# A change to a kernel

A Trainium2 kernel in raw Bass. Each change is traced through the code before it is run; then its result is given, and at the end why.

## The inputs

From the reference program:

~~~python
D_MODEL = 1024
BATCH = 1
SEQ = 1024
DEPTH = 2
RET_HEADS = 4
RET_DK = 128
RET_DV = 256
RET_CHUNK = 128
RET_QK_W = RET_HEADS * RET_DK
RET_V_W = RET_HEADS * RET_DV
DN_HEADS = 8
DN_DK = 128
DN_DV = 128
DN_CHUNK = 64
DN_QK_W = DN_HEADS * DN_DK
DN_V_W = DN_HEADS * DN_DV
CONV_K = 4
CONV_W = 2 * DN_QK_W + DN_V_W
ROPE_BASE = 10000.0
EPS = 1e-6
SPLITS = (RET_QK_W, RET_QK_W, RET_V_W, RET_V_W,
          DN_QK_W, DN_QK_W, DN_V_W, DN_V_W, DN_HEADS, DN_HEADS,
          D_MODEL, D_MODEL)
IN_W = sum(SPLITS)
kernel_name = "hybrid_retention_gated_deltanet_parallel"
_drawn_inputs = setup_inputs
def setup_inputs(seed: int = 0) -> dict:
    key = jax.random.key(seed)
    ks = jax.random.split(key, 12)
    f32 = jnp.float32
    x = jax.random.normal(ks[0], (BATCH, SEQ, D_MODEL), f32)
    norm_gain = 1.0 + 0.02 * jax.random.normal(ks[1], (DEPTH, D_MODEL), f32)
    w_in = jax.random.normal(ks[2], (DEPTH, D_MODEL, IN_W), f32) * D_MODEL ** -0.5
    conv_w = jax.random.normal(ks[3], (DEPTH, CONV_K, CONV_W), f32) * CONV_K ** -0.5
    a_log = jnp.log(jax.random.uniform(ks[4], (DEPTH, DN_HEADS), f32, 1.0, 16.0))
    dt = jnp.exp(jax.random.uniform(ks[5], (DEPTH, DN_HEADS), f32, np.log(1e-3), np.log(1e-1)))
    dt_bias = dt + jnp.log(-jnp.expm1(-dt))
    dn_norm_gain = 1.0 + 0.02 * jax.random.normal(ks[6], (DEPTH, DN_DV), f32)
    w_up_ret = jax.random.normal(ks[7], (DEPTH, RET_V_W, D_MODEL), f32) * RET_V_W ** -0.5
    w_up_dn = jax.random.normal(ks[8], (DEPTH, DN_V_W, D_MODEL), f32) * DN_V_W ** -0.5
    w_out = jax.random.normal(ks[9], (DEPTH, D_MODEL, D_MODEL), f32) * D_MODEL ** -0.5
    final_gain = 1.0 + 0.02 * jax.random.normal(ks[10], (D_MODEL,), f32)
    return {"x": x, "norm_gain": norm_gain, "w_in": w_in, "conv_w": conv_w, "a_log": a_log,
            "dt_bias": dt_bias, "dn_norm_gain": dn_norm_gain, "w_up_ret": w_up_ret,
            "w_up_dn": w_up_dn, "w_out": w_out, "final_gain": final_gain}
def setup_inputs(seed=0):
    import zlib
    import numpy as np
    out = dict(_drawn_inputs(seed))
    spreads = {}
    factors = {'dn_norm_gain': 6.295, 'final_gain': 2.92}
    for name, (base, spread) in spreads.items():
        noise = np.random.default_rng([zlib.crc32(name.encode()), seed]).standard_normal(out[name].shape)
        drawn = base * np.exp(spread * noise) if base else spread * noise
        out[name] = __import__('jax').numpy.asarray(drawn.astype(out[name].dtype))
    for name, factor in factors.items():
        out[name] = (out[name] * factor).astype(out[name].dtype)
    return out
~~~

## The kernel

This version passes the check below. Parts that the changes do not touch are left out, as marked.

~~~python
from contextlib import ExitStack
import numpy as np
import concourse.bass as bass
from concourse import mybir
F32 = mybir.dt.float32
F32R = mybir.dt.float32r
ALU = mybir.AluOpType
ACT = mybir.ActivationFunctionType
P = 128
D_MODEL, SEQ, DEPTH = 1024, 1024, 2
KT = D_MODEL // P
HALF = 512
NHALF = SEQ // HALF
CPH = HALF // P
NCH = SEQ // P
RH, RDV = 4, 256
# ... lines 17 to 24 left out
BASE = 16
NB = P // BASE
LEVELS = [16, 32, 64]
NLV = len(LEVELS)
LVW = P // 2
STAGES = 6
LOW_POOL, LOW_VECTOR = (0, 2, 4, 6), (1, 3, 5, 7)
LVC = LVW + 2
# ... lines 33 to 45 left out
C_E = C_LV + (NLV - 1) * LVW
# ... lines 47 to 49 left out
ARENA = 29984
O_ALL_AT = 13312
HIGH_AT = O_ALL_AT + KT * SEQ
# ... lines 53 to 56 left out
        self.sem, self.per = handle, per
    def after(self, t, k):
        return t * self.per + (self.per + k)
def constants():
# ... lines 61 to 64 left out
    for s in LEVELS[:-1]:
        level = (row // (2 * s) == col // (2 * s)) & (row % (2 * s) < s) & (col % (2 * s) >= s)
        parts.append(level.reshape(P, P // (2 * s), 2, s)[:, :, 1, :].reshape(P, LVW))
# ... lines 68 to 71 left out
    ang = (np.arange(SEQ, dtype=np.float32)[:, None] * inv[None, :]).astype(np.float32).T
# ... lines 73 to 81 left out
    return {"masks": masks, "rope": rope.reshape(P, 2 * SEQ), "ret": ret.astype(np.float32)}
UNIT_BLOCKS = {"first": "QVDR", "even": "KZQ", "odd": "VDR", "even_last": ("Z", "rk", "rq"), "odd_last": ("rv0", "rv1")}
def unit_schedule(kind):
# ... lines 85 to 87 left out
    def at(n, *step):
        slots[n].append(step)
# ... lines 90 to 99 left out
    def begin(n, d, between=()):
        at(n, "gram", d)
        for step in between:
# ... lines 103 to 105 left out
        at(n + 2, "nl", d)
    if first:
        at(0, "gram", 0)
        at(0, "diag", 0)
        at(2, "gc")
        at(2, "split", 0)
        at(4, "rows")
        at(5, "keys", 0)
        at(8, "split", 1)
        at(9, "mask", 0)
        at(9, "dec", 0)
        at(10, "nl", 0)
        at(10, "low", 1)
        at(11, "kc")
        at(12, "kt")
        at(12, "vs")
        at(12, "start")
        at(14, "qt")
        at(17, "kq")
        at(20, "split", 2)
        at(21, "spread")
        at(21, "turn", 0)
        at(22, "low", 2)
        at(23, "level_v", 0)
        at(23, "mask", 1)
        at(23, "qe")
        at(25, "level_x", 0)
        at(25, "kq_decay")
        at(25, "mask_t", 1)
        at(26, "turn", 1)
        at(26, "level_v", 1)
        at(26, "dec", 1)
        at(26, "split", 3)
        at(28, "level_x", 1)
        at(29, "turn", 2)
        at(29, "level_v", 2)
        at(29, "low", 3)
        at(31, "level_x", 2)
# ... lines 144 to 150 left out
        at(5, "qe")
        at(7, "kq")
        solve, spread_at, vt = 3, 8, 19
    if kind != "odd_last":
        for k in range(BASE - 1):
            at(solve + k // 3, "solve", k)
        for n in range(NLV if not first else 0):
            if n == 0:
                at(spread_at, "spread")
            if n:
                at(spread_at + 1 + 3 * n, "turn", n)
                at(spread_at + 1 + 3 * n, "level_v", n)
                at(spread_at + 3 + 3 * n, "level_x", n)
            else:
                slots[spread_at + 1][0:0] = [("turn", 0), ("level_v", 0)]
                slots[spread_at + 3][0:0] = [("level_x", 0)]
        at(vt, "vt")
    if first:
        begin(25, 1)
    if kind != "first":
        at(14, "on")
    if kind == "even":
        at(11, "head_scalars")
    if kind in ("even", "odd"):
        at(12, "mask", 1)
        at(14, "dec", 1)
        begin(15, 1, ("ob",))
    def taps(i):
        return [("conv", i, k) for k in range(TAPS)] + [("tanh", i)]
    waiting = {"first": taps(1), "odd": taps(3), "odd_last": [("rope", 1, 1)]}.get(kind, [])
    out, pieces, ropes = [], 0, []
    def spread(n):
        nonlocal waiting
        silus = []
        while waiting and (n > 0 or waiting[0][0] in ("split", "z_silu")):
            x = waiting.pop(0)
            out.append(x)
            if x[0] == "tanh":
                silus.append(("silu", x[1]))
            elif x[0] not in ("split", "z_silu"):
                n -= 1
        waiting = silus + waiting
    for n, steps in enumerate(slots):
        out.extend(steps)
        ahead = []
        for _ in range(2):
# ... lines 197 to 230 left out
def build(nc, x, norm_gain, w_in, conv_w, a_log, dt_bias, dn_gain, w_up_ret, w_up_dn, w_out, final_gain,
          masks, rope, ret, out):
    ctx = ExitStack()
    with ctx:
        def sb(name, shape, dt=F32):
            return ctx.enter_context(nc.sbuf_tensor(name, shape, dt))
        def signal(name, per):
            s = Signal(ctx.enter_context(nc.semaphore(name)), per)
            signals.append(s)
            return s
# ... lines 241 to 243 left out
        act_hi = sb("act_hi", [P, KT, SEQ], F32R)
        act_lo = sb("act_lo", [P, KT, SEQ], F32R)
# ... lines 246 to 256 left out
        arena = sb("arena", [P, ARENA])
        ident, upper, ones = mk[:, C_ID:C_ID + P], mk[:, C_UP:C_UP + P], mk[:, C_ONE:C_ONE + P]
        def lower(ap, i):
            return ap.rearrange("p (g w s) -> p g w s", w=2, s=LEVELS[i])[:, :, 1, :]
        def bcast4(ap):
            return ap.unsqueeze(1).to_broadcast([P, CPH, P])
        place = {"at": 0}
        def plan(at=0):
            place["at"] = at
        o_all = nc.alloc_sbuf_tensor_at("o_all", [P, KT, SEQ], F32, offset=arena_at + 4 * O_ALL_AT)
        def ar(name, shape, dt=F32):
            n = int(np.prod(shape[1:]))
            a = place["at"]
            place["at"] = a + n
            assert place["at"] <= ARENA, (name, place)
            if dt is F32:
                v = arena[:, a:a + n]
# ... lines 274 to 280 left out
        raw = ar("raw", [P, 2, SEQ + 4])
        acc = ar("acc", [P, 2, HALF])
        th = ar("th", [P, 2, HALF])
        kqv_at = place["at"]
        kqv = ar("kqv", [P, 3, SEQ])
        gate_t = ar("gate_t", [P, 2, HALF])
        sq = ar("sq", [P, HALF])
        sz = ar("sz", [P, SEQ])
# ... lines 289 to 294 left out
        nl = decl
        on = gd
        kc, kd, vb, aT, qd, xT = ([ar(n, [P, CPH, P]) for _ in range(2)] for n in ("kc", "kd", "vb", "aT", "qd", "xT"))
        lb = ar("lb", [P, CPH, BASE * BASE])
        vv = ar("vv", [P, CPH, LVW])
        xs, xm = vv[:, 0, :].rearrange("p (c i) -> p c i", c=CPH), vv[:, 1, :].rearrange("p (c i) -> p c i", c=CPH)
        uu = ar("uu", [P, P])
        vn = ar("vn", [P, 2, P])
        state = ar("state", [P, 2, P])
        ky = ar("ky", [P, 6, CPH])
        nse, egl, qe = (ar(n, [P, 2, CPH]) for n in ("nse", "egl", "qe"))
        og = ar("og", [P, 3, CPH])
        qss = ar("qss", [P, CPH])
        assert place["at"] <= HIGH_AT, place
        plan(HIGH_AT)
        rope_t = ar("rope_t", [P, 2, SEQ])
        swap_at = place["at"]
        swap = ar("swap", [P, 2, HALF])
        rkq = ar("rkq", [P, 2, SEQ])
        xc = arena[:, place["at"] + SEQ:place["at"] + SEQ + CPH * LVW + 2]
        rvt_hi = ar("rvt_hi", [P, NCH, RDV], F32R)
        xc4 = xc[:, 0:CPH * LVW].rearrange("p (c t) -> p c t", c=CPH)
        rt_at = place["at"]
        rt1 = ar("rt1", [P, HALF])
        rt2 = ar("rt2", [P, HALF])
        rcon = ar("rcon", [P, 2 * P + 2])
        def parts(name, at):
            plan(at)
            hi = ar(f"{name}_hi", [P, CPH, P], F32R)
            lo_at = place["at"]
            whole = ar(name, [P, CPH, P])
            plan(lo_at)
            return whole, hi, ar(f"{name}_lo", [P, CPH, P], F32R)
        rqd, rqd_hi, rqd_lo = parts("rqd", rt_at)
        rsc, rsc_hi, rsc_lo = parts("rsc", swap_at)
        plan()
        rth = ar("rth", [P, 2, HALF])
        rsz = ar("rsz", [P, 2, SEQ])
        ron_at = place["at"]
        ron = ar("ron", [P, CPH, RDV])
        rkd, rkd_hi, rkd_lo = parts("rkd", ron_at)
        plan(kqv_at)
# ... lines 337 to 342 left out
        ret_end = place["at"]
# ... lines 344 to 347 left out
        o_hi = ar("o_hi", [P, KT, SEQ], F32R)
        place["at"] = max(place["at"], ret_end)
# ... lines 350 to 352 left out
        assert place["at"] <= O_ALL_AT, place
        plan(HIGH_AT)
        o_lo = ar("o_lo", [P, KT, SEQ], F32R)
        plan()
        ssq0, diag0 = (ar(n, [P, HALF]) for n in ("ssq0", "diag0"))
        plan(2 * SEQ)
        w_raw2 = ar("w_raw2", [P, KT, P])
        fg_row = ar("fg_row", [P, D_MODEL])
        plan(5 * SEQ + 8)
# ... lines 362 to 364 left out
        assert place["at"] <= KT * SEQ, place
        plan(KT * SEQ + 4 * HALF)
        hfull = ar("hfull", [P, HBUF, HALF])
        prow = arena[0:ROWS, place["at"]:place["at"] + P]
        place["at"] += P
        assert place["at"] <= O_ALL_AT, place
# ... lines 371 to 378 left out
        ba = arena[0:32, place["at"]:place["at"] + SEQ]
        place["at"] += SEQ
        btk = ar("btk", [P, NCH, 16])
        sp = ar("sp", [P, 4, NCH * DH])
        rows8 = arena[0:DH, place["at"]:place["at"] + SEQ]
        place["at"] += SEQ
        dense_ps = ctx.enter_context(nc.psum_tensor("dense_ps", [P, 2, HALF], F32))
        wk = [ctx.enter_context(nc.psum_tensor(f"work{n}", [P, HALF], F32)) for n in range(6)]
# ... lines 387 to 401 left out
        x_dram = nc.dram_tensor("x_scratch", [KT, P, SEQ], F32)
        gate_dram = nc.dram_tensor("gate_scratch", [2, KT, P, SEQ], F32)
        l_dram = nc.dram_tensor("l_scratch", [NB, CPH, BASE, BASE], F32)
        o_dram = nc.dram_tensor("o_scratch", [DH, P, SEQ], F32)
        row_dram = nc.dram_tensor("row_scratch", [DH, SEQ], F32)
# ... lines 407 to 434 left out
        b_st = signal("rows_stored", 16)
        raw_ok = signal("raw_ready", 6)
        conv_s = signal("conv_steps", 24)
        th_ok, zt_ok = signal("tanh_ready", 6), signal("z_tanh", 2)
        kqv_ok = signal("kqv_ready", 6)
        sz_ok = signal("z_silu_ready", 2)
        gt_ok = signal("gate_tanh_ready", 4)
        gt_st = [signal("gate_stored0", 32), signal("gate_stored1", 32)]
        row_in = signal("gc_row_loaded", 16)
        hs_ok = signal("head_scalars", 1)
        m_ok, dec_ok = signal("masked_gc", 2), signal("decay_ready", 2)
        egc_ok, egl_ok, qd_ok = signal("exp_gc_ready", 1), signal("exp_gc_last", 1), signal("q_dec_ready", 1)
        gram_ps, kt_ps, qt_ps = signal("gram_psum", 1), signal("k_tokens_psum", 1), signal("q_tokens_psum", 1)
        kq_ps, vt_ps = signal("kq_psum", 1), signal("v_tokens_psum", 1)
        ky_s, ky_p, vs_ok = signal("key_scalars", 6), signal("key_power", 1), signal("v_scale", 1)
        nl_ok, sv_s = signal("neg_l_ready", 1), signal("solve_steps", 2 * BASE - 2)
        l_st, l_in = signal("l_blocks_stored", 16 * NB), signal("l_blocks_loaded", 32)
        xs_ok = signal("solve_start_ready", 1)
        x_ok = signal("x_ready", NLV)
        v_ps, vv_ok = signal("level_v_psum", NLV), signal("level_v_ready", NLV)
        xp_ps, xt_ok = signal("level_x_psum", NLV), signal("xT_ready", NLV + 1)
        kc_ok, kd_ok, aT_ok, vb_ok = signal("k_kept", 1), signal("k_dec_ready", 1), signal("attnT_ready", 1), signal("vbeta_ready", 1)
        sq_ok, qe_s = signal("q_squares", 1), signal("q_norm_term", 2)
        ks_ps = [signal("k_state_psum0", CPH - 1), signal("k_state_psum1", CPH)]
        uu_ok = [signal("u_ready0", CPH - 1), signal("u_ready1", CPH)]
        xu_ps, vn_ok = signal("v_new_psum", CPH), signal("v_new_ready", CPH)
        st_ps, st_ok, o_ps = signal("state_psum", CPH), signal("state_ready", CPH), signal("o_psum", CPH)
        osq_ok, og_s, og_p, on_ok = signal("o_squares", 1), signal("o_norm_steps", 2), signal("o_power", 1), signal("o_normed", 1)
        ob_ps, ob_ok = signal("o_back_psum", 1), signal("o_ready", 1)
        o_st = [signal("o_stored0", 16), signal("o_stored1", 16)]
        rope_in = signal("rope_loaded", 16)
        rc_in = signal("ret_consts_loaded", 16)
        swap_ok = signal("swap_ready", 8)
        rrot, rpart = signal("rope_parts", 8), signal("rope_ready", 4)
        rv_ok, rth_ok, rsz_ok = signal("rv_ready", 4), signal("rz_tanh", 4), signal("rz_silu", 4)
        rtok_ps = signal("ret_tokens_psum", 2)
        rsc_ps, rvl_ok = signal("ret_scores_psum", 2), signal("ret_values_lo", 4)
        rop_ok, rhi_ok = signal("ret_operands", len(RET_OPERANDS)), signal("ret_operands_hi", len(RET_PARTS))
# ... lines 473 to 507 left out
        def w_src(t, what, col=0):
            return what[t, :, bass.ds(col, P)].rearrange("(k p) n -> p k n", p=P)
        @block.sync
        def _(eng):
# ... lines 512 to 550 left out
            for l in range(DEPTH):
# ... lines 552 to 568 left out
                def l_store(u, half):
                    t = (l * (2 * DH) + u)
                    eng.wait_ge(nl_ok.sem, nl_ok.after(t, 1))
                    eng.wait_ge(l_in.sem, l_in.after(t, 0))
                    for a in range(NB if u else NB // 2):
                        seg = slice(BASE * a, BASE * (a + 1))
                        eng.dma_start(l_dram[a].rearrange("c i k -> i c k"), nl[half][seg, :, seg]).then_inc(l_st.sem, 16)
# ... lines 576 to 647 left out
                if more:
                    layer_loads(n + NBLK, l + 1)
                    eng.wait_ge(xn_ok.sem, xn_ok.after(l * (NHALF * KT) + NHALF * KT - 1, 1))
                    eng.dma_start(x_dram[:, :, HALF:SEQ].rearrange("k p t -> p k t"), o_all[:, :, HALF:SEQ])\
# ... lines 652 to 677 left out
        def _(eng):
            for s in signals[0::5]:
                eng.sem_inc(s.sem, s.per)
            def turn(bank, blocks):
                for c, src in enumerate(blocks):
                    mm = eng.transpose(wk[bank][:, c * P:(c + 1) * P], src, ident)
                return mm
            def dense_pieces(g, slot, hi, lo, inc=1, ready=None, halves=range(NHALF), bank=None, order=None):
                for b in halves:
                    seg = slice(b * HALF, (b + 1) * HALF)
                    to = b if bank is None else bank
                    for k in range(KT):
# ... lines 690 to 700 left out
                        mm = eng.matmul(dense_ps[:, to, :], w_lo[:, slot, k, :], hi[:, k, seg],
                                        start=False, stop=(k == KT - 1))
                        if k == KT - 1:
                            mm.then_inc(dense_ok[to].sem, inc)
# ... lines 705 to 708 left out
            def v_pieces(g, h):
                hi, lo = v_weights(h)
                eng.wait_ge(w_lo_ok.sem, w_lo_ok.after(g + 1, 1))
                for i in range(NCH // 2):
                    eng.wait_ge(dense_free[i % 2].sem, dense_free[i % 2].after(g + i // 2, 0))
                    for a in range(2):
                        tok = slice((2 * i + a) * P, (2 * i + a + 1) * P)
                        dst = dense_ps[:, i % 2, a * RDV:(a + 1) * RDV]
                        for k in range(KT):
                            eng.matmul(dst, act_hi[:, k, tok], hi[:, k, :], start=(k == 0), stop=False)
                            eng.matmul(dst, act_lo[:, k, tok], hi[:, k, :], start=False, stop=False)
                            mm = eng.matmul(dst, act_hi[:, k, tok], lo[:, k, :], start=False, stop=(k == KT - 1))
                            if a == 1 and k == KT - 1:
                                mm.then_inc(dense_ok[i % 2].sem, 1)
                            if k % 2:
                                yield
            def gate_pieces(g, b, bank, order, ready):
# ... lines 726 to 728 left out
                for k in range(KT):
# ... lines 730 to 733 left out
                    mm = eng.matmul(dense_ps[0:16, bank, :], w_hi[:, BLK_BA % 2, k, 0:16], act_lo[:, k, seg],
                                    start=False, stop=(k == KT - 1))
                    if k == KT - 1:
                        mm.then_inc(dense_ok[bank].sem, 2)
                    yield
            def norm_tokens(t, b):
                eng.wait_ge(n_add.sem, n_add.after(2 * (t - 1) + b, KT))
                for c in range(CPH):
                    mm = eng.matmul(wk[2][:, 4 * b + c:4 * b + c + 1], ssq[b][:, c * P:(c + 1) * P], ones[:, 0:1],
                                    start=True, stop=True)
                mm.then_inc(n_ps.sem, 1)
# ... lines 745 to 752 left out
            def turn_out(i):
                if i == 0:
                    eng.wait_ge(xn_ok.sem, xn_ok.after((DEPTH - 1) * (NHALF * KT) + KT - 1, 1))
                for a in range(2):
                    if i >= 3:
                        eng.wait_ge(out_ok, 2 * (i - 3) + a + 1)
                    for c in range(4):
                        mm = turn_chunk(i, a, c)
                    mm.then_inc(out_ps, 1)
            def turn_early(i):
                eng.wait_ge(xn_ok.sem, xn_ok.after(DEPTH * NHALF * KT - 3, 1))
                for a in range(2):
                    eng.wait_ge(out_ok, 2 * (i - 3) + a + 1)
                    for c in range(4 - 2 * a):
                        mm = turn_chunk(i, a, c)
                    mm.then_inc(out_ps, 1)
# ... lines 769 to 772 left out
            def turn_late(i):
                eng.wait_ge(xn_ok.sem, xn_ok.after(DEPTH * NHALF * KT - 1, 1 + i - CPH))
                for c in range(3 if i < NCH - 1 else 0, 4):
                    mm = turn_chunk(i, 1, c)
                mm.then_inc(out_ps, 1)
            def last_pieces():
                g = n + BLK_OUT + NHALF * KT - 1
                for part in range(2):
                    to = 1 - part
                    seg = slice(HALF + part * HALF // 2, HALF + (part + 1) * HALF // 2)
                    dst = dense_ps[:, to, 0:HALF // 2]
# ... lines 784 to 788 left out
                    for k in range(KT):
                        w = g % 2
                        eng.matmul(dst, w_hi[:, w, k, :], act_hi[:, k, seg], start=(k == 0), stop=False)
                        eng.matmul(dst, w_hi[:, w, k, :], act_lo[:, k, seg], start=False, stop=False)
                        mm = eng.matmul(dst, w_lo[:, w, k, :], act_hi[:, k, seg], start=False, stop=(k == KT - 1))
                        if k == KT - 1:
                            mm.then_inc(dense_ok[to].sem, 1)
# ... lines 796 to 812 left out
            for l in range(DEPTH):
# ... lines 814 to 849 left out
                for c in range(NCH):
                    mm = eng.matmul(wk[1][:, 16 * c:16 * c + 16], ba[:, c * P:(c + 1) * P], mk[0:32, C_E:C_E + 16],
                                    start=True, stop=True)
                mm.then_inc(b_tokps.sem, 1)
                for _ in keys1:
                    pass
                def delta_unit(kind, h):
                    b = 0 if kind in ("even", "even_last") else 1
                    nb = 1 - b
# ... lines 859 to 873 left out
                    def ch(j, c):
                        return kqv[:, j, nb * HALF + c * P:nb * HALF + (c + 1) * P]
                    for step in unit_schedule(kind):
# ... lines 877 to 884 left out
                        elif what == "rows":
                            eng.wait_ge(b_act.sem, b_act.after(l, 7))
                            eng.wait_ge(b_dve.sem, b_dve.after(l, 8))
                            for c in range(NCH):
                                mm = eng.transpose(wk[c // 4][0:DH, (c % 4) * P:(c % 4 + 1) * P], small[:, 1, :, c], ident)
                            mm.then_inc(b_rowps.sem, 1)
                        elif what == "gram":
                            d = step[1]
                            half = (nb + d) % 2
                            eng.wait_ge(kqv_ok.sem, kqv_ok.after(hc if d else hn, 1 + half))
                            eng.wait_ge(nl_ok.sem, nl_ok.after(tn, 1 if d and t is not None else 0))
                            bank = 0 if d and t is None else 3
                            for c in range(CPH):
                                k_c = kqv[:, 0, half * HALF + c * P:half * HALF + (c + 1) * P]
                                mm = eng.matmul(wk[bank][:, c * P:(c + 1) * P], k_c, k_c, start=True, stop=True)
                            mm.then_inc(gram_ps.sem, 1)
# ... lines 901 to 903 left out
                        elif what == "qt":
                            eng.wait_ge(kqv_ok.sem, kqv_ok.after(hn, 3 + nb))
                            if t is not None:
                                eng.wait_ge(ob_ok.sem, ob_ok.after(t, 0))
                            turn(1 + nb, [ch(1, c) for c in range(CPH)]).then_inc(qt_ps.sem, 1)
                        elif what == "kq":
                            eng.wait_ge(kqv_ok.sem, kqv_ok.after(hn, 3 + nb))
                            eng.wait_ge(sq_ok.sem, sq_ok.after(tn, 1))
                            for c in range(CPH):
                                mm = eng.matmul(wk[1 + nb][:, c * P:(c + 1) * P], ch(0, c), ch(1, c), start=True, stop=True)
                            mm.then_inc(kq_ps.sem, 1)
                        elif what == "vt":
                            eng.wait_ge(kqv_ok.sem, kqv_ok.after(hn, 5 + nb))
                            if t is not None:
                                eng.wait_ge(st_ok.sem, st_ok.after(t, CPH))
                            else:
                                eng.wait_ge(nl_ok.sem, nl_ok.after(tn, 2))
                            turn(0, [ch(2, c) for c in range(CPH)]).then_inc(vt_ps.sem, 1)
                        elif what == "level_v":
                            i = step[1]
                            eng.wait_ge(xt_ok.sem, xt_ok.after(tn, i + 1))
                            if i == 0:
                                eng.wait_ge(nl_ok.sem, nl_ok.after(tn, 1))
                                eng.wait_ge(kd_ok.sem, kd_ok.after(tn, 1))
                            for c in range(CPH):
                                dst = slice(c * LVW, (c + 1) * LVW)
# ... lines 930 to 938 stand in the diff
                            i = step[1]
                            eng.wait_ge(x_ok.sem, x_ok.after(tn, i + 1))
                            eng.wait_ge(vv_ok.sem, vv_ok.after(tn, i + 1))
                            for c in range(CPH):
                                dst = slice(c * LVW, (c + 1) * LVW)
                                if i == 0:
                                    mm = eng.matmul(wk[5][0:LV0, dst], xx[0:LV0, c, 0:LV0], vv[0:LV0, c, :], start=True, stop=True)
                                elif i == 1:
                                    mm = eng.matmul(wk[5][0:LVC, dst], xc[0:LV0, c * LVW:c * LVW + LVC], vv[0:LV0, c, :], start=True, stop=True)
                                else:
                                    mm = eng.matmul(wk[5][0:LVC, dst], xx[0:LV0, c, 0:LVC], vv[0:LV0, c, :], start=True, stop=True)
                            mm.then_inc(xp_ps.sem, 1)
                        elif what == "ks":
                            c = step[1]
                            if b == 0 and c == 0:
                                continue
# ... lines 955 to 960 left out
                        elif what == "xu":
# ... lines 962 to 968 left out
                            eng.matmul(wk[0][:, P:2 * P], xT[b][:, c, :], u, start=True, stop=True).then_inc(xu_ps.sem, 1)
                        elif what == "so":
# ... lines 971 to 978 left out
                            dst = wk[1 + b][:, c * P:(c + 1) * P]
# ... lines 980 to 982 left out
                            if final:
                                eng.matmul(dst, qd[b][:, c, :], state[:, c % 2, :], start=True, stop=False)\
                                   .then_inc(st_ps.sem, 1)
                            elif not first:
                                eng.matmul(dst, qd[b][:, c, :], state[:, c % 2, :], start=True, stop=False)
                            eng.matmul(dst, aT[b][:, c, :], vn[:, c % 2, :], start=first, stop=True).then_inc(o_ps.sem, 1)
# ... lines 989 to 1006 left out
                def ret_head(h, last):
# ... lines 1008 to 1017 left out
                    for hf in range(NHALF):
# ... lines 1019 to 1030 left out
                        for c in range(CPH):
                            mm = eng.matmul(wk[1][:, c * P:(c + 1) * P], ch(rkq[:, 0, :], c), ch(rkq[:, 1, :], c),
                                            start=True, stop=True)
                        mm.then_inc(rsc_ps.sem, 1)
# ... lines 1035 to 1037 left out
                        for c in range(CPH):
# ... lines 1039 to 1044 left out
                            dst = wk[4 if c < 2 else 1][:, (c % 2) * RDV:(c % 2 + 1) * RDV]
                            if c == 0:
                                eng.wait_ge(rlo_ok.sem, rlo_ok.after(t, RET_PARTS[f"s{hf}"]))
                            mm = three(dst, (rsc_hi[:, c, :], rsc_lo[:, c, :]), (rvt_hi[:, cc, :], rvt_lo[:, cc, :]),
                                       True, cc == 0)
                            if cc:
                                eng.wait_ge(rlo_ok.sem, rlo_ok.after(t, RET_PARTS[f"state{cc}"]))
                                mm = three(dst, (rqd_hi[:, c, :], rqd_lo[:, c, :]),
                                           (rstate_hi[:, cc % 2, :], rstate_lo[:, cc % 2, :]), False, True)
                            mm.then_inc(ro_ps.sem, 1)
# ... lines 1055 to 1108 left out
            for part, k in last_pieces():
# ... lines 1110 to 1115 left out
                if part and k == 4:
                    for c in range(4):
                        mm = turn_chunk(7, 0, c)
                    mm.then_inc(out_ps, 1)
# ... lines 1120 to 1123 left out
        def _(eng):
# ... lines 1125 to 1135 left out
            def norm_hi(t, b, k):
                eng.wait_ge(n_full.sem, n_full.after(2 * t + b, k + 1))
                eng.activation(act_hi[:, k, b * HALF:(b + 1) * HALF], hfull[:, k % HBUF, :], ACT.Copy).then_inc(n_hi.sem, 1)
# ... lines 1139 to 1144 left out
            def token_tile(i, a):
                eng.wait_ge(xin_ps, 2 * i + a + 1)
                eng.activation(o_all[:, 4 * a:4 * a + 4, i * P:(i + 1) * P], chunks(2 * (i % 2) + a), ACT.Copy)\
# ... lines 1148 to 1167 left out
            for l in range(DEPTH):
                n = l * NBLK
                def raw_evac(g, t, i):
# ... lines 1171 to 1173 left out
                    eng.activation(raw[:, j % 2, 3 + b * HALF:3 + (b + 1) * HALF], dense_ps[:, b, :], ACT.Copy)\
# ... lines 1175 to 1177 left out
                def split_hi(g, slot):
# ... lines 1179 to 1181 left out
                    eng.activation(w_hi[:, slot, :, :], w_raw[:, :, :], ACT.Copy).then_inc(w_hi_ok.sem, 1)
# ... lines 1183 to 1186 left out
                def gates_evac(b):
                    eng.wait_ge(dense_ok[1 - b].sem, dense_ok[1 - b].after(n + b, 2))
                    eng.activation(ba[:, b * HALF:(b + 1) * HALF], dense_ps[0:32, 1 - b, :], ACT.Copy)\
# ... lines 1190 to 1212 left out
                def ret_swap(t, g, j, b):
                    eng.wait_ge(dense_ok[b].sem, dense_ok[b].after(g, 1))
                    eng.wait_ge(rrot.sem, rrot.after(t, 4 * j + 2 * b - 2))
                    for s in range(2):
                        eng.activation(swap[64 * s:64 * s + 64, b, :], dense_ps[64 - 64 * s:128 - 64 * s, b, :],
                                       ACT.Copy).then_inc(swap_ok.sem, 1)
                def ret_v(t, g, e, b):
# ... lines 1220 to 1222 left out
                    eng.activation(rvt_hi[:, two, :], dense_ps[:, b, :].rearrange("p (c d) -> p c d", c=2), ACT.Copy)\
                       .then_inc(rv_ok.sem, 1)
                def ret_hi(t, of, hi, whole):
                    eng.wait_ge(rop_ok.sem, rop_ok.after(t, RET_OPERANDS[of]))
                    eng.activation(hi[:, :, :], whole, ACT.Copy).then_inc(rhi_ok.sem, 1)
                raw_evac(n + 2, l * DH, 1)
                def delta_unit(kind, h):
                    b = 0 if kind in ("even", "even_last") else 1
                    nb = 1 - b
# ... lines 1232 to 1239 left out
                    for step in unit_schedule(kind):
                        what = step[0]
                        if what == "gc":
# ... lines 1243 to 1245 left out
                            eng.activation(small[:, 1, :, :], wk[4][:, 0:64].rearrange("p (c h) -> p h c", h=DH), ACT.Copy)\
# ... lines 1247 to 1251 left out
                            eng.activation(small[:, 4, :, :], small[:, 1, :, :], ACT.Copy, scale=-1.0).then_inc(b_act.sem, 1)
                        elif what == "rows":
                            eng.wait_ge(b_rowps.sem, b_rowps.after(l, 1))
                            eng.activation(rows8[:, HALF:SEQ], wk[1][0:DH, :], ACT.Copy).then_inc(b_rows.sem, 1)
                        elif what == "evac":
                            blk, of, half = step[1:]
                            gg = g + (g0 + blk)
                            if of in "KQV":
                                raw_evac(gg, hc, 2 * "KQV".index(of) + half)
                            elif of == "Z":
# ... lines 1262 to 1266 left out
                            elif of in "DR":
                                a = "DR".index(of)
# ... lines 1269 to 1282 left out
                            elif of in ("rk", "rq"):
                                ret_swap(l * RH, gg, ("rk", "rq").index(of), half)
                            else:
                                ret_v(l * RH, gg, int(of[2]), half)
# ... lines 1287 to 1291 left out
                        elif what == "dec":
                            w, wb = tn + step[1], (nb + step[1]) % 2
# ... lines 1294 to 1297 left out
                                                     bias=hs[:, 1, CPH * wb + c:CPH * wb + c + 1])
                            ins.then_inc(dec_ok.sem, 1)
                            eng.wait_ge(m_ok.sem, m_ok.after(w, 2))
                            for c in range(CPH):
                                ins = eng.activation(dect[:, c, :], dect[:, c, :], ACT.Exp,
                                                     bias=hs[:, 4, CPH * wb + c:CPH * wb + c + 1])
                            ins.then_inc(dec_ok.sem, 1)
                            eng.wait_ge(row_in.sem, row_in.after(w, 16))
                            eng.wait_ge(qd_ok.sem, qd_ok.after(w, 0))
                            eng.activation(egcb.rearrange("p c t -> p (c t)"), gcb, ACT.Exp).then_inc(egc_ok.sem, 1)
                            eng.wait_ge(egc_ok.sem, egc_ok.after(w, 1))
                            if t is not None:
                                eng.wait_ge(st_ok.sem, st_ok.after(t, CPH))
                            eng.activation(egl[:, wb, :], egcb[:, :, P - 1], ACT.Copy).then_inc(egl_ok.sem, 1)
                        elif what == "nl" and kind == "first" and step[1] == 0:
                            eng.wait_ge(nl_ok.sem, nl_ok.after(tn, 1))
                            eng.wait_ge(l_in.sem, l_in.after(tn, 0))
                            for a in range(NB // 2, NB):
                                seg = slice(BASE * a, BASE * (a + 1))
                                eng.dma_start(l_dram[a].rearrange("c i k -> i c k"), nl[0][seg, :, seg]).then_inc(l_st.sem, 16)
                        elif what == "start":
                            eng.wait_ge(xp_ps.sem, xp_ps.after(tn, 0))
                            eng.activation(xs, mk[:, C_E:C_E + BASE].unsqueeze(1).to_broadcast([P, CPH, BASE]), ACT.Copy)\
                               .then_inc(xs_ok.sem, 1)
                        elif what == "kc":
                            eng.wait_ge(kqv_ok.sem, kqv_ok.after(hn, 1 + nb))
                            if t is not None:
                                eng.wait_ge(ks_ps[nb].sem, ks_ps[nb].after(hz, 0 if nb else CPH - 1))
                            eng.activation(kc[nb], kqv[:, 0, nb * HALF:(nb + 1) * HALF].rearrange("p (c t) -> p c t", c=CPH),
                                           ACT.Copy).then_inc(kc_ok.sem, 1)
                        elif what == "kq" and kind == "first":
                            eng.wait_ge(l_in.sem, l_in.after(tn, 32))
                            eng.wait_ge(w_lo_ok.sem, w_lo_ok.after(n + BLK_FIRST + 3, 0))
                            eng.dma_start(w_raw[:, :, :], w_src(l, w_in, GR0)).then_inc(w_in_ok.sem, 16)
                            eng.dma_start(gcb, row_dram[0:1, HALF:SEQ].to_broadcast([P, HALF])).then_inc(row_in.sem, 16)
                        elif what == "qt":
                            eng.wait_ge(qt_ps.sem, qt_ps.after(tn, 1))
                            if t is not None:
                                eng.wait_ge(og_s.sem, og_s.after(t, 0))
                            eng.activation(sq, wk[1 + nb][:, :], ACT.Square).then_inc(sq_ok.sem, 1)
                        elif what == "xu":
# ... lines 1339 to 1341 left out
                            eng.activation(vn[:, c % 2, :], wk[0][:, P:2 * P], ACT.Copy).then_inc(vn_ok.sem, 1)
# ... lines 1343 to 1366 left out
                def o_d_hi(i):
# ... lines 1368 to 1371 left out
                    eng.activation(act_hi[:, k, b * HALF:(b + 1) * HALF], stage[:, s, :], ACT.Copy)\
# ... lines 1373 to 1376 left out
                def ret_head(h, last):
# ... lines 1378 to 1388 left out
                    for hf in range(NHALF):
# ... lines 1390 to 1396 left out
                        for c in range(CPH):
# ... lines 1398 to 1400 left out
                            if cc < NCH - 1:
                                eng.wait_ge(rst_ok.sem, rst_ok.after(t, cc + 1))
                                eng.wait_ge(ro_ps.sem, ro_ps.after(t, cc))
                                eng.activation(rstate_hi[:, (cc + 1) % 2, :], rstate[:, (cc + 1) % 2, :], ACT.Copy)\
# ... lines 1405 to 1428 left out
                for i in range(KT, 2 * KT):
# ... lines 1430 to 1434 left out
                    if i == KT + 3:
                        eng.wait_ge(rsz_ok.sem, rsz_ok.after(l * RH + RH - 1, 4))
                        eng.activation(o_hi[:, 0, :], o_all[:, 0, :], ACT.Copy).then_inc(oh_ok.sem, 1)
                eng.wait_ge(rob_ok.sem, rob_ok.after(l * RH + RH - 1, 4))
                for k in range(1, KT):
                    eng.activation(o_hi[:, k, :], o_all[:, k, :], ACT.Copy).then_inc(oh_ok.sem, 1)
# ... lines 1441 to 1470 left out
            def root_scale(i, a):
                eng.wait_ge(fin_rs, i // 2 + 1)
                eng.wait_ge(tile_moved[i - 4], 32)
                eng.activation(xout[:, i % 4, a * HALF:(a + 1) * HALF], out_banks[i][a], ACT.Copy, scale=fms[:, 2, i:i + 1])\
# ... lines 1475 to 1480 left out
        def _(eng):
# ... lines 1482 to 1619 left out
            for l in range(DEPTH):
# ... lines 1621 to 1702 left out
                def ret_low(t, of, lo, whole, hi):
                    eng.wait_ge(rhi_ok.sem, rhi_ok.after(t, RET_PARTS[of]))
# ... lines 1705 to 1715 left out
                def od_low(k):
                    eng.wait_ge(od_hi.sem, od_hi.after(l, KT + k + 1))
                    eng.tensor_tensor(act_lo[:, k, HALF:SEQ], stage[:, (KT + k) % STAGES, :],
                                      act_hi[:, k, HALF:SEQ].bitcast(F32), ALU.subtract).then_inc(od_lo_v.sem, 1)
# ... lines 1720 to 1727 left out
                def delta_unit(kind, h):
                    b = 0 if kind in ("even", "even_last") else 1
                    nb = 1 - b
# ... lines 1731 to 1738 left out
                    ns_of = slice(CPH * nb, CPH * nb + CPH)
                    chunk_rows = gcb.rearrange("p (c t) -> p c t", c=CPH)
                    for step in unit_schedule(kind):
# ... lines 1742 to 1768 left out
                        elif what == "mask" and kind == "first":
                            w = tn + step[1]
                            eng.wait_ge(row_in.sem, row_in.after(w, 16))
                            eng.tensor_tensor(decl[(nb + step[1]) % 2], bcast4(mk[:, C_NL:C_NL + P]), chunk_rows,
# ... lines 1773 to 1811 left out
                        elif what == "keys":
                            tw = (tn + step[1])
                            half = (nb + step[1]) % 2
# ... lines 1815 to 1825 left out
                        elif what == "nl":
                            tw = (tn + step[1])
                            own, bank = nl[(nb + step[1]) % 2], 0 if step[1] and t is None else 3
                            eng.wait_ge(ky_s.sem, ky_s.after(tw, 6))
                            eng.wait_ge(dec_ok.sem, dec_ok.after(tw, 1))
                            for c in range(CPH):
                                ins = eng.scalar_tensor_tensor(out=own[:, c, :], in0=wk[bank][:, c * P:(c + 1) * P],
                                                               scalar=ky[:, 3, c:c + 1], in1=own[:, c, :],
                                                               op0=ALU.mult, op1=ALU.mult)
                            ins.then_inc(nl_ok.sem, 1)
                        elif what == "kt":
                            eng.wait_ge(kt_ps.sem, kt_ps.after(tn, 1))
                            if t is not None:
                                eng.wait_ge(st_ps.sem, st_ps.after(t, 0))
                            eng.tensor_tensor(kd[nb], chunks(4), per_token(hs[:, 3, ns_of]), ALU.mult).then_inc(kd_ok.sem, 1)
                        elif what == "vs":
                            eng.wait_ge(ky_p.sem, ky_p.after(tn, 1))
                            eng.scalar_tensor_tensor(out=ky[:, 5, :], in0=ky[:, 4, :], scalar=0.5, in1=hs[:, 0, ns_of],
                                                     op0=ALU.mult, op1=ALU.mult).then_inc(vs_ok.sem, 1)
                        elif what == "qe":
                            if t is None:
                                eng.memset(xc, 0.0).then_inc(zeros_ok.sem, 1)
                                eng.wait_ge(zeros_ok.sem, zeros_ok.after(l, 2))
                            eng.wait_ge(sq_ok.sem, sq_ok.after(tn, 1))
                            eng.tensor_reduce(qss, sq.rearrange("p (c t) -> p c t", c=CPH), mybir.AxisListType.X, ALU.add)\
                               .then_inc(qe_s.sem, 1)
                            eng.wait_ge(qe_s.sem, qe_s.after(tn, 1))
                            eng.tensor_scalar(qe[:, nb, :], qss, 4.0 * EPS * DK, 16.0 * EPS * EPS * DK, ALU.mult, ALU.add)\
                               .then_inc(qe_s.sem, 1)
                        elif what == ("kq_decay" if kind == "first" else "kq"):
                            eng.wait_ge(kq_ps.sem, kq_ps.after(tn, 1))
                            eng.wait_ge(dec_ok.sem, dec_ok.after(tn, 2))
                            if t is not None:
                                eng.wait_ge(o_ps.sem, o_ps.after(t, 0))
                            eng.tensor_tensor(aT[nb], chunks(1 + nb), dect, ALU.mult).then_inc(aT_ok.sem, 1)
                        elif what == "vt":
                            eng.wait_ge(vt_ps.sem, vt_ps.after(tn, 1))
                            eng.wait_ge(vs_ok.sem, vs_ok.after(tn, 1))
                            eng.tensor_tensor(vb[nb], chunks(0), per_token(ky[:, 5, :]), ALU.mult).then_inc(vb_ok.sem, 1)
                        elif what == "turn":
                            i = step[1]
                            eng.wait_ge(xt_ok.sem, xt_ok.after(tn, i + 1))
                            eng.wait_ge(xp_ps.sem, xp_ps.after(tn, i))
                            if i == 0:
                                eng.transpose(xx.rearrange("p c t -> p (c t)"), xT[nb].rearrange("p c t -> p (c t)"))\
# ... lines 1871 to 1877 stand in the diff
                                eng.transpose(xx[32:64, :, 0:32], xT[nb][0:32, :, 32:64]).then_inc(x_ok.sem, 1)
                        elif what == "level_v":
                            i = step[1]
                            eng.wait_ge(v_ps.sem, v_ps.after(tn, i + 1))
                            if i == 0:
                                level = mk[0:LV0, C_LV + i * LVW:C_LV + (i + 1) * LVW].unsqueeze(1).to_broadcast([LV0, CPH, LVW])
                                eng.tensor_tensor(vv[0:LV0], wk[4][0:LV0, 0:CPH * LVW].rearrange("p (c t) -> p c t", c=CPH), level,
# ... lines 1885 to 1892 stand in the diff
                            eng.wait_ge(xp_ps.sem, xp_ps.after(tn, i + 1))
                            new = wk[5][:, 0:CPH * LVW].rearrange("p (c t) -> p c t", c=CPH)
                            if i == 0:
                                part = lower(xT[nb].rearrange("p c t -> p (c t)"), i)[0:LV0]
                                eng.tensor_tensor(part, part, wk[5][0:LV0, 0:CPH * LVW].rearrange("p (g s) -> p g s", s=LEVELS[i]),
                                                  ALU.add).then_inc(xt_ok.sem, 1)
                            elif i == 1:
                                eng.tensor_copy(xT[nb][0:32, :, 32:64], new[0:32, :, 0:32])
                                eng.tensor_copy(xT[nb][64:96, :, 96:128], new[32:64, :, 32:64]).then_inc(xt_ok.sem, 1)
                            else:
                                eng.tensor_copy(xT[nb][0:LVW, :, LVW:P], new[0:LVW]).then_inc(xt_ok.sem, 1)
                        elif what == "solve":
                            k = step[1]
                            left = BASE - 1 - k
                            if k == 0:
                                eng.wait_ge(xs_ok.sem, xs_ok.after(tn, 1))
# ... lines 1909 to 1917 left out
                        elif what == "spread":
# ... lines 1919 to 1921 left out
                            eng.tensor_tensor(xT[nb].rearrange("p c (a i) -> p c a i", i=BASE),
# ... lines 1923 to 2083 left out
                def gated(f, dst):
# ... lines 2085 to 2087 left out
                    eng.scalar_tensor_tensor(out=dst, in0=gy[:, s, :], scalar=1.0, in1=dense_ps[:, s, :],
# ... lines 2089 to 2187 left out
        def _(eng):
# ... lines 2189 to 2229 left out
            for l in range(DEPTH):
# ... lines 2231 to 2233 left out
                def delta_unit(kind, h):
                    b = 0 if kind in ("even", "even_last") else 1
                    nb = 1 - b
# ... lines 2237 to 2244 left out
                    for step in unit_schedule(kind):
# ... lines 2246 to 2252 left out
                        elif what == "mask" and kind != "first":
                            w = tn + step[1]
                            eng.wait_ge(row_in.sem, row_in.after(w, 16))
                            eng.wait_ge(v_ps.sem, v_ps.after(w - 1 if step[1] else w, 0))
                            eng.tensor_tensor(decl[(nb + step[1]) % 2], bcast4(mk[:, C_NL:C_NL + P]), gcb3, ALU.subtract).then_inc(m_ok.sem, 1)
# ... lines 2258 to 2264 left out
                        elif what == "qt":
                            eng.wait_ge(kqv_ok.sem, kqv_ok.after(hn, 3 + nb))
# ... lines 2267 to 2269 left out
                            eng.tensor_tensor(qd[nb], kqv[:, 1, nb * HALF:(nb + 1) * HALF]
# ... lines 2271 to 2308 left out
                for k in LOW_POOL:
                    eng.wait_ge(od_hi.sem, od_hi.after(l, KT + k + 1))
                    eng.tensor_tensor(act_lo[:, k, HALF:SEQ], stage[:, (KT + k) % STAGES, :],
                                      act_hi[:, k, HALF:SEQ].bitcast(F32), ALU.subtract).then_inc(od_lo_p.sem, 1)
# ... lines 2313 to 2346 left out
def kernel(**inputs):
# ... lines 2348 to 2356 left out
    out = nc.dram_tensor("out_0", [1, SEQ, D_MODEL], F32, kind="ExternalOutput").ap()
# ... lines 2358 to 2360 left out
~~~

## The check

Each version is built for the chip and then run in the instruction-level simulator with its race detector on. The run must end, and the outputs must be finite and agree with the reference within bounds. A version can fail by a data race, a semaphore race, a deadlock, NaN or inf, wrong values, a read of memory that it has not written, or a refusal by the build. The simulator fills memory that was never written with NaN and refuses most reads of bytes that still belong to an earlier tile. The race detector takes semaphore waits and drains, with what follows from them, as order. Queue order serves between TensorE's matmuls and transposes, except in the row-tile case below; on another engine it does not order a compute instruction's write after an earlier compute instruction's read, whatever the distance. It also counts as data races, when nothing orders them, two engines on one PSUM bank and 32-partition quadrant, reads included; two matmuls from different row tiles of one tiling mode into one bank and quadrant; and two Pool instructions in which different Q7 cores both read or both write the same 16 partitions, the cores being counted from each operand's start partition. A wait on an engine's compute instruction covers its earlier compute instructions. Most reads of SBUF or PSUM bytes last written under another tensor's name are refused, padding included.

## Change 1, to the kernel above

~~~diff
--- before.py
+++ after.py
@@ -930,9 +930,12 @@
                                 if i == 0:
                                     mm = eng.matmul(wk[4][0:LV0, dst], nl[nb][:, c, 0:LV0], lower(xT[nb][:, c, :], i),
                                                     start=True, stop=True)
+                                elif i == 1:
+                                    firsts = nl[nb][:, c, :].rearrange("p (g w s) -> p g w s", w=2, s=LEVELS[i])[:, :, 0, :]
+                                    mm = eng.matmul(wk[4][0:LVW, dst], firsts, lower(xT[nb][:, c, :], i),
+                                                    start=True, stop=True)
                                 else:
-                                    w = 3 * P // 4 if i == 1 else LVC
-                                    mm = eng.matmul(wk[4][0:w, dst], nl[nb][:, c, 0:w], lower(xT[nb][:, c, :], i),
+                                    mm = eng.matmul(wk[4][0:LVC, dst], nl[nb][:, c, 0:LVC], lower(xT[nb][:, c, :], i),
                                                     start=True, stop=True)
                             mm.then_inc(v_ps.sem, 1)
                         elif what == "level_x":
@@ -1871,7 +1874,7 @@
                                    .then_inc(x_ok.sem, 1)
                             elif i == 1:
                                 eng.transpose(xc4[0:32, :, 0:32], xT[nb][0:32, :, 0:32])
-                                eng.transpose(xc4[64:96, :, 32:64], xT[nb][64:96, :, 64:96]).then_inc(x_ok.sem, 1)
+                                eng.transpose(xc4[32:64, :, 32:64], xT[nb][64:96, :, 64:96]).then_inc(x_ok.sem, 1)
                                 eng.transpose(xx[0:32, :, 0:32], xT[nb][0:32, :, 0:32])
                                 eng.transpose(xx[32:64, :, 32:64], xT[nb][32:64, :, 32:64])
                             else:
@@ -1885,8 +1888,7 @@
                                                   ALU.mult).then_inc(vv_ok.sem, 1)
                             else:
                                 eng.wait_ge(xp_ps.sem, xp_ps.after(tn, i))
-                                w = P - LEVELS[i]
-                                eng.tensor_copy(vv[0:w], wk[4][0:w, 0:CPH * LVW].rearrange("p (c t) -> p c t", c=CPH))\
+                                eng.tensor_copy(vv[0:LVW], wk[4][0:LVW, 0:CPH * LVW].rearrange("p (c t) -> p c t", c=CPH))\
                                    .then_inc(vv_ok.sem, 1)
                         elif what == "level_x":
                             i = step[1]
~~~

### Trace

1. Hunks in order.
 - TensorE `level_v`, i = 1: stationary becomes `firsts`, the 32-wide first halves of `nl[nb][:, c, :]`; output shrinks from `wk[4][0:96, dst]` to `wk[4][0:64, dst]`.
 - TensorE `level_v`, i = 2: `w` is spelled `LVC` = 66, unchanged.
 - Vector `turn`, i = 1: second block goes to `xc4[32:64, :, 32:64]` instead of rows 64:96.
 - Vector `level_v`, i ≥ 1: copies `vv[0:64]` instead of `vv[0:P - LEVELS[i]]` (96 at i = 1, 64 at i = 2).
 - No semaphore, wait or allocation changes.

2. Index check of `firsts`. With s = 32, w = 2, the 128 columns give g = 2; `[:, :, 0, :]` selects 0..31 and 64..95, hence [128, 2, 32], 64 columns. Output row r < 32 is old row r, and row 32 + r is old row 64 + r. The moving operand `lower(xT, 1)` is columns 32..63 and 96..127, 64 wide, matching `dst` (64 fp32 columns). At c = 3, `dst` is 192..255, inside one 512-column bank.

3. Is a two-run stationary operand legal? It starts from dim 0 with 128 partitions, then element steps 64 and 1 inside the row. The Trainium skill's SBUF page says an operand takes partitions from dim 0 and later dims as element steps, so the form fits. The passing code already gives a 3-D moving operand with a 2-D output. A strided, 3-D stationary is not printed elsewhere; this stays a small build risk.

4. Does M = 64 bring a tiling hazard? K stays 128, so all rows of the array are used and there are no separate row tiles. Output starts at partition 0. M = 16 with K = 128 is already used by `dense_ps[0:16, bank, :]`. Both quadrants 0 and 1 are written in full. Each chunk has `start=True, stop=True`, so clearing a bank's bits loses no partial sum.

5. Vector copy: reads `wk[4][0:64, 0:256]`, all written by four matmuls c = 0..3; `v_ps` count i + 1 = 2 covers them. Overwriting `vv` waits `xp_ps.after(tn, 1)`, the level-0 `level_x` that read it. Readers then wait `vv_ok` 2. Order is complete.

6. Does the product still pair correctly? At i = 1, `level_x` computes `xc[0:LV0, c*64 : c*64+66]` transposed times `vv[0:LV0]`. Columns 0..31 of `xc` are nonzero only at rows 0:32, giving out rows 0:32 from `vv` rows 0:32. Columns 32..63 are now nonzero only at rows 32:64, giving out rows 32:64 from `vv` rows 32:64, which hold old rows 64:96. The consumer takes `new[0:32, :, 0:32]` and `new[32:64, :, 32:64]`. Cross terms land in other columns and are dropped. Both moves agree.

7. Are the remaining rows harmless? `xc` is cleared by `eng.memset(xc, 0.0)` in the first unit of each layer, at slot 23, before `turn` 1 at slot 26. Up to the layer's last `level_x`, only the two blocks are written afterwards, the same in every unit that has a `turn`, so rows 64 and up remain zero until then. `vv` rows from 64 to LV0 now keep level-0 data, written by `vv[0:LV0]` and finite; zero times finite is zero. Out rows 64 and 65 come from the next chunk's columns and are never used; for c = 3 they read columns 256, 257, covered by the two extra elements.

8. Level 2: contraction runs over `xx[0:LV0, c, 0:66]`. `vv` rows 64 and up held level-1 results before and hold level-0 results now. `xx` rows 64 and up in columns 0..63 are off-diagonal blocks of the full level-0 transpose of a block-diagonal matrix, hence zero; the printed level-1 refills touch rows 0:64 only. The i = 2 line for `xx` is left out but was not changed. The sum is unaffected.

9. Transpose from partitions 64:96 to 32:64: one SBUF input, 32×32 blocks. An existing `xx[32:64, :, 0:32]` from `xT[nb][0:32, :, 32:64]` already crosses quadrants, so the form is accepted. It has one input, so the two-input hang rule does not apply. It reads `xT` after `xt_ok` 2, and `x_ok` is still attached to the later of the two `xc` writes. TensorE's previous read of `xc`, in the preceding unit, precedes the awaited `xp_ps` counts.

10. Weighing: values, coverage and order hold. The riskiest new access is the strided stationary `firsts`; its shape closes by the 64-column count against `wk[4][0:LVW, dst]`. The forecast is a pass, with a build refusal of that operand as the main residue.

Verdict before the run: it passes the check (chance of passing: 87 in 100).

### Result

The version was refused by the build.

~~~text
AssertionError: matmul: the stationary operand (lhsT) lowers to [[29984, 128], [64, 2], [1, 32]], which must be a [K, M] pattern with exactly one free dimension (got 3 dims including the partition dim); slice or rearrange lhsT so its free dims merge (the compiler back end: "RHS AP can only have one free dimension")
  line 2360, in kernel: build(nc, *args, out)
  line 677, in build: @block.tensor
  line 997, in _: delta_unit("first", -1)
  line 935, in delta_unit: mm = eng.matmul(wk[4][0:LVW, dst], firsts, lower(xT[nb][:, c, :], i),
~~~

## Trying a fix

The build refuses the `level_v` stationary operand `firsts`, introduced by the change and reached from `delta_unit("first", -1)`. In its lowered pattern, [29984, 128] is the partition dim, with `ARENA` as row step; [64, 2] and [1, 32] are two free dims. Columns 0..31 and 64..95 jump by 33 between runs, so no single step covers them and they cannot merge. Step 3 took that form as legal; a plain matmul's stationary operand (no DoubleRow) may have only one free dim after merging. The repair needs a stationary slice whose free dims merge into one and, with the block kept in `xc4[32:64, :, 32:64]`, must still leave old rows 64:96 in `vv[32:64]`. Columns 0..95 give that slice; two Vector copies can pack the rows. Two 32-column matmuls would also do, but need an output starting at partition 32. The other printed stationary slices have one free dim.

~~~diff
--- before.py
+++ after.py
@@ -932,6 +932,5 @@
                                                     start=True, stop=True)
                                 elif i == 1:
-                                    firsts = nl[nb][:, c, :].rearrange("p (g w s) -> p g w s", w=2, s=LEVELS[i])[:, :, 0, :]
-                                    mm = eng.matmul(wk[4][0:LVW, dst], firsts, lower(xT[nb][:, c, :], i),
+                                    mm = eng.matmul(wk[4][0:3 * P // 4, dst], nl[nb][:, c, 0:3 * P // 4], lower(xT[nb][:, c, :], i),
                                                     start=True, stop=True)
                                 else:
@@ -1889,6 +1888,10 @@
                             else:
                                 eng.wait_ge(xp_ps.sem, xp_ps.after(tn, i))
-                                eng.tensor_copy(vv[0:LVW], wk[4][0:LVW, 0:CPH * LVW].rearrange("p (c t) -> p c t", c=CPH))\
-                                   .then_inc(vv_ok.sem, 1)
+                                new = wk[4][:, 0:CPH * LVW].rearrange("p (c t) -> p c t", c=CPH)
+                                if i == 1:
+                                    eng.tensor_copy(vv[0:32], new[0:32])
+                                    eng.tensor_copy(vv[32:64], new[64:96]).then_inc(vv_ok.sem, 1)
+                                else:
+                                    eng.tensor_copy(vv[0:LVW], new[0:LVW]).then_inc(vv_ok.sem, 1)
                         elif what == "level_x":
                             i = step[1]
~~~

The stationary slice is again 96 contiguous columns, so the refusal should go. `vv[32:64]` receives PSUM rows 64:96, which pair with `xc4[32:64]`. The two copies write disjoint rows after the same waits; the increment on the second covers the first, so `vv_ok` keeps its count. The copy from 64:96 to 32:64 has one input, and `level_x` already moves rows across quadrants. The residue is a fault in the compact layout hidden by the refusal, which seems unlikely. Chance of passing: 94 in 100.

The patched version passed the check.

The run confirms that the contiguous 96-column slice builds and that the packed `vv` and `xc4` rows give right values in order; it was not run on a chip. The patch cures the fault. It gives up the 64-row PSUM product, since `level_v` at `i == 1` writes 96 rows again, and takes two Vector copies for one. The alternative of two 32-column matmuls was not run.

## Why change 1 failed

Two free dims of more than one element each, like these, merge only when the outer step equals the inner count times the inner step; here 64 differs from 32 × 1. The build's message sets the limit of one free dim for lhsT. Before the change, the slice `nl[nb][:, c, 0:w]` protected these lines: one run of 96 columns at `i == 1`, gap included. The refusal falls while `build` traces the unit, before any simulation.

On a chip. The build refuses this version, so no program exists and nothing reaches a chip.

The trace in hindsight. Step 3 went wrong. It asked the right question about "a two-run stationary operand" but leaned on the statement of the Trainium skill's SBUF page that later dims are element steps. That describes operands in general, and an instruction can be narrower. The moving operand `lower(xT[nb][:, c, :], i)` is no evidence either, being the other operand with its own limits.

The printed code gave no support for the form either: the lhsT patterns `nl[nb][:, c, 0:LV0]`, `xx[0:LV0, c, 0:LVC]`, `xc[0:LV0, c * LVW:c * LVW + LVC]` and `k_c` are single runs. Testing the merge would have shown two free dims, which no printed stationary operand has.

Step 10 called this the riskiest access, but closed it by the 64-column count, which checks size and not form. The pairing in step 6 and the cross-quadrant transpose in step 9 are kept in the patched version, which passed. The 64-row product of step 4 is not, so no run has tried it.

Step 8 has two slips that the refusal does not turn on. The i = 2 line for `xx` is printed: `eng.transpose(xx[32:64, :, 0:32], xT[nb][0:32, :, 32:64])`, which writes rows 32:64 only. Before the change the level-1 copy ended at row 95 of `vv`, so of the rows from 64 up only 64:96 held level-1 results.

To carry over. When a change slices or rearranges a plain matmul's stationary operand, test whether its free dims of more than one element merge into one (outer step equal to inner count times inner step). Multi-dimensional moving operands are no evidence for the stationary side.
